# A change to a kernel

A Trainium2 kernel in Tile. Each change is traced through the code before it is run; then its result is given, and at the end why.

## The inputs

From the reference program:

~~~python
D_MODEL = 1024
BATCH = 1
SEQ = 256
DEPTH = 2
CHUNK = 64
Q_BLOCK = 128
N_BRANCH = 3
BRANCH_W = D_MODEL
EPS = 1e-6
FOX_HD = 64
FOX_HEADS = BRANCH_W // FOX_HD
SSM_HD = 64
SSM_HEADS = BRANCH_W // SSM_HD
SSM_W = SSM_HEADS * SSM_HD
SSM_GROUPS = 4
SSM_STATE = 128
SSM_CONV_K = 4
SSM_CONV_DIM = SSM_W + 2 * SSM_GROUPS * SSM_STATE
DIFF_HD = 64
DIFF_HEADS = BRANCH_W // (2 * DIFF_HD)
DIFF_QK_W = DIFF_HEADS * 2 * DIFF_HD
DIFF_V_W = DIFF_HEADS * 2 * DIFF_HD
ROPE_THETA = 500000.0
ROT_DIM = DIFF_HD // 4
SPLIT_SIZES = (
    BRANCH_W, BRANCH_W, BRANCH_W, FOX_HEADS, BRANCH_W,
    SSM_W, SSM_CONV_DIM, SSM_HEADS,
    DIFF_QK_W, DIFF_QK_W, DIFF_V_W, DIFF_V_W,
    N_BRANCH * D_MODEL,
)
N_IN = sum(SPLIT_SIZES)
kernel_name = 'hybrid_fox_ssd_diffattn_streaming'
_drawn_inputs = setup_inputs
def setup_inputs(seed: int = 0) -> dict:
    key = jax.random.key(seed)
    ks = jax.random.split(key, 16)
    f32 = jnp.float32
    x = jax.random.normal(ks[0], (BATCH, SEQ, D_MODEL), f32)
    norm_w = 1.0 + 0.02 * jax.random.normal(ks[1], (DEPTH, D_MODEL), f32)
    w_in = jax.random.normal(ks[2], (DEPTH, D_MODEL, N_IN), f32) * D_MODEL ** -0.5
    b_forget = jax.random.uniform(ks[3], (DEPTH, FOX_HEADS), f32, minval=1.0, maxval=4.0)
    conv_w = jax.random.normal(ks[4], (DEPTH, SSM_CONV_K, SSM_CONV_DIM), f32) * SSM_CONV_K ** -0.5
    conv_b = 0.01 * jax.random.normal(ks[5], (DEPTH, SSM_CONV_DIM), f32)
    dt0 = jnp.exp(jax.random.uniform(ks[6], (DEPTH, SSM_HEADS), f32,
                                     minval=math.log(1e-3), maxval=math.log(1e-1)))
    dt_bias = dt0 + jnp.log(-jnp.expm1(-dt0))
    a_log = jnp.log(jax.random.uniform(ks[7], (DEPTH, SSM_HEADS), f32, minval=1.0, maxval=16.0))
    d_skip = 1.0 + 0.02 * jax.random.normal(ks[8], (DEPTH, SSM_HEADS), f32)
    ssm_norm_w = 1.0 + 0.02 * jax.random.normal(ks[9], (DEPTH, SSM_W), f32)
    diff_lambda = 0.1 * jax.random.normal(ks[10], (DEPTH, 4, DIFF_HD), f32)
    subln_w = 1.0 + 0.02 * jax.random.normal(ks[11], (DEPTH, 2 * DIFF_HD), f32)
    w_branch = jax.random.normal(ks[12], (DEPTH, N_BRANCH, BRANCH_W, D_MODEL), f32) * BRANCH_W ** -0.5
    w_out = jax.random.normal(ks[13], (DEPTH, D_MODEL, D_MODEL), f32) * D_MODEL ** -0.5
    final_norm_w = 1.0 + 0.02 * jax.random.normal(ks[14], (D_MODEL,), f32)
    return {'x': x, 'norm_w': norm_w, 'w_in': w_in, 'b_forget': b_forget, 'conv_w': conv_w,
            'conv_b': conv_b, 'dt_bias': dt_bias, 'a_log': a_log, 'd_skip': d_skip,
            'ssm_norm_w': ssm_norm_w, 'diff_lambda': diff_lambda, 'subln_w': subln_w,
            'w_branch': w_branch, 'w_out': w_out, 'final_norm_w': final_norm_w}
def setup_inputs(seed=0):
    import zlib
    import numpy as np
    out = dict(_drawn_inputs(seed))
    spreads = {}
    factors = {'conv_b': 5.626,
     'd_skip': 6.725,
     'ssm_norm_w': 4.139,
     'diff_lambda': 4.025,
     'subln_w': 8.0,
     'final_norm_w': 2.873}
    for name, (base, spread) in spreads.items():
        noise = np.random.default_rng([zlib.crc32(name.encode()), seed]).standard_normal(out[name].shape)
        drawn = base * np.exp(spread * noise) if base else spread * noise
        out[name] = jnp.asarray(drawn.astype(out[name].dtype))
    for name, factor in factors.items():
        out[name] = (out[name] * factor).astype(out[name].dtype)
    return out
~~~

## The kernel

This version passes the check below.

~~~python
import math
from contextlib import ExitStack
import numpy as np
import concourse.bass as bass
import concourse.tile as tile
from concourse import mybir
from concourse.masks import make_identity
from concourse._compat import with_exitstack
F32 = mybir.dt.float32
F32R = mybir.dt.float32r
AF = mybir.ActivationFunctionType
ALU = mybir.AluOpType
AX = mybir.AxisListType
P = 128
D = 1024
T = 256
DEPTH = 2
EPS = 1e-6
NEG = -1.0e30
BIG = 3.0e38
KT = D // P
UNITS = 4
KU = KT // UNITS
FQ, FK, FV, FF, FG = 0, 1024, 2048, 3072, 3088
SZ, SX, SB, SC, SDT = 4112, 5136, 6160, 6672, 7184
DQ, DK, DV, DG, MG = 7200, 8224, 9248, 10272, 11296
BUDGET = 3.0
URGENT = 3000
WARM = 24
BEHIND = 1
ACTSQ = (2, 4)
def rope_tables():
    pos = np.arange(T, dtype=np.float32)
    inv = np.float32(500000.0) ** (-np.arange(0, 16, 2, dtype=np.float32) / np.float32(16))
    ang = (pos[:, None] * inv[None, :]).astype(np.float32)
    c, s = np.cos(ang).T, np.sin(ang).T
    cos = np.tile(np.concatenate([c, c]), (8, 1))
    sin = np.tile(np.concatenate([-s, s]), (8, 1))
    return np.ascontiguousarray(np.stack([cos, sin], axis=1).astype(np.float32))
def chunk_list():
    names = []
    names += [("fv0", [("w", FV, 512)]), ("fv1", [("w", FV + 512, 272)]),
              ("fv2", [("w", FV + 784, 240), ("w", FF, 16), ("w", SDT, 16)])]
    col = dict(fq0=FQ, fk0=FK, fg0=FG, fq1=FQ + 512, fk1=FK + 512, fg1=FG + 512,
               sB=SB, sC=SC, sx0=SX, sx1=SX + 512, sz0=SZ, sz1=SZ + 512,
               dq0=DQ, dk0=DK, dv0=DV, dv1=DV + 512, dq1=DQ + 512, dk1=DK + 512, dg0=DG, dg1=DG + 512)
    col.update({f"mg{n}{c}": MG + n * D + 512 * c for n in range(3) for c in range(2)})
    order = ["fq0", "fk0", "fg0", "fq1", "fk1", "fg1", "sB", "sC", "sx0", "sx1", "mg00", "mg01", "wb00", "wb01",
             "sz0", "sz1", "dq0", "dk0", "dv0", "dv1", "dq1", "dk1", "dg0", "dg1",
             "mg10", "mg11", "wb10", "wb11", "mg20", "mg21", "wb20", "wb21", "wo0", "wo1"]
    for k in order:
        if k in col:
            names.append((k, [("w", col[k], 512)]))
        elif k[:2] == "wb":
            names.append((k, [("b" + k[2], 512 * int(k[3]), 512)]))
        else:
            names.append((k, [("o", 512 * int(k[2]), 512)]))
    out, off = [], 0
    for l in range(DEPTH):
        for k, parts in names:
            n = sum(p[2] for p in parts)
            out.append((l, k, parts, off, n))
            off += D * n
    return out, off
def pack_weights(w_in, w_branch, w_out):
    chunks, total = chunk_list()
    flat = np.empty(total, w_in.dtype)
    for l, k, parts, off, n in chunks:
        src = []
        for t, c, m in parts:
            a = w_in[l] if t == "w" else w_out[l] if t == "o" else w_branch[l, int(t[1])]
            src.append(a[:, c:c + m])
        a = np.concatenate(src, axis=1) if len(src) > 1 else src[0]
        flat[off:off + D * n] = a.reshape(UNITS, KU, P, n).transpose(0, 2, 1, 3).reshape(-1)
    return flat
def pack_small(conv_w, conv_b, ssm_norm_w, subln_w):
    rows = np.concatenate([conv_w.reshape(DEPTH, 64, P), conv_b.reshape(DEPTH, 16, P),
                           ssm_norm_w.reshape(DEPTH, 8, P), subln_w.reshape(DEPTH, 1, P)], axis=1)
    return np.ascontiguousarray(rows.transpose(0, 2, 1))
@with_exitstack
def trunk(ctx: ExitStack, tc: tile.TileContext, x, norm_w, weights, small, vectors,
          final_norm_w, rope_t, out):
    nc = tc.nc
    V, S, G, PE = nc.vector, nc.scalar, nc.gpsimd, nc.tensor
    const = ctx.enter_context(tc.tile_pool(name="const", bufs=1))
    wraw = ctx.enter_context(tc.tile_pool(name="wraw", bufs=4))
    wsp = ctx.enter_context(tc.tile_pool(name="wsp", bufs=8))
    ap = ctx.enter_context(tc.tile_pool(name="ap", bufs=20))
    sp = ctx.enter_context(tc.tile_pool(name="sp", bufs=5))
    tp = ctx.enter_context(tc.tile_pool(name="tp", bufs=2))
    sm = ctx.enter_context(tc.tile_pool(name="sm", bufs=2))
    dr = ctx.enter_context(tc.tile_pool(name="dr", bufs=1, space=bass.MemoryType.DRAM))
    pp = ctx.enter_context(tc.tile_pool(name="pp", bufs=3, space=bass.MemoryType.PSUM))
    pq = ctx.enter_context(tc.tile_pool(name="pq", bufs=3, space=bass.MemoryType.PSUM))
    pt = ctx.enter_context(tc.tile_pool(name="pt", bufs=2, space=bass.MemoryType.PSUM))
    SMALL = nc.sync
    def a4(shape=None):
        return ap.tile(shape or [P, 4, 256], F32, name="a4")
    def halves():
        return tuple([ap.tile([P, 4, 256], F32R, name="a4") for _ in range(2)] for _ in range(2))
    def at(half, kt):
        return half[kt // 4][:, kt % 4, :]
    def bank(pool, name):
        return pool.tile([P, 512], F32, name=name)
    ident = const.tile([P, P], F32, name="ident")
    upper = const.tile([P, P], F32, name="upper")
    ones = const.tile([P, P], F32, name="ones")
    bmask = const.tile([P, 384], F32, name="bmask")
    mhalf = const.tile([P, 8], F32, name="mhalf")
    rot = const.tile([P, 2, T], F32, name="rot")
    def constants():
        make_identity(nc, ident)
        G.memset(ones, 1.0)
        G.memset(upper, 1.0)
        G.affine_select(out=upper, in_=upper, pattern=[[1, P]], compare_op=ALU.is_ge,
                        fill=0.0, base=0, channel_multiplier=-1)
        G.memset(bmask, 0.0)
        G.memset(bmask[0:64, 64:P], NEG)
        G.memset(bmask[0:64, 320:384], NEG)
        G.memset(mhalf, -0.5)
    par = [dict() for _ in range(DEPTH)]
    def load_params(l):
        d = par[l]
        lam_init = 0.8 - 0.6 * math.exp(-0.3 * l)
        pT = const.tile([P, 89], F32, name=f"pT{l}")
        nc.sync.dma_start(pT, small[l])
        br = const.tile([P, 320], F32, name=f"br{l}")
        nc.sync.dma_start(br, vectors[l].partition_broadcast(P))
        V.tensor_scalar(out=pT[:, 0:80], in0=pT[:, 0:80], scalar1=0.5, scalar2=None, op0=ALU.mult)
        V.tensor_scalar(out=pT[:, 88:89], in0=pT[:, 88:89], scalar1=0.5 * (1.0 - lam_init),
                        scalar2=None, op0=ALU.mult)
        d["conv"] = lambda j, k: pT[:, k * 16 + j:k * 16 + j + 1]
        d["convb"] = lambda j: pT[:, 64 + j:65 + j]
        d["snw"] = lambda j: pT[:, 80 + j:81 + j]
        d["subln"] = pT[:, 88:89]
        d["bias"] = br[:, 0:32]
        S.activation(out=br[:, 32:48], in_=br[:, 32:48], func=AF.Exp)
        d["ea"] = br[:, 32:48]
        d["dskip"] = br[:, 48:64]
        lv = br[:, 64:320].rearrange("p (a d) -> p a d", d=64)
        ls = const.tile([P, 2], F32, name=f"ls{l}")
        V.tensor_tensor(out=lv[:, 0::2, :], in0=lv[:, 0::2, :], in1=lv[:, 1::2, :], op=ALU.mult)
        V.tensor_reduce(out=ls, in_=lv[:, 0::2, :], axis=AX.X, op=ALU.add)
        S.activation(out=ls, in_=ls, func=AF.Exp)
        nlam = const.tile([P, 1], F32, name=f"nlam{l}")
        V.tensor_tensor(out=nlam, in0=ls[:, 1:2], in1=ls[:, 0:1], op=ALU.subtract)
        V.tensor_scalar(out=nlam, in0=nlam, scalar1=-lam_init, scalar2=None, op0=ALU.add)
        d["nlam"] = nlam
    def rstd_of(ss, n, eps, width):
        r = sm.tile([P, 8], F32, name="rstd")
        V.tensor_scalar(out=r[:, 0:width], in0=ss, scalar1=1.0 / n, scalar2=eps,
                        op0=ALU.mult, op1=ALU.add)
        G.tensor_tensor(out=r[:, 0:width], in0=r[:, 0:width], in1=mhalf[:, 0:width], op=ALU.pow)
        return r
    def split_bank(ps, hi, lo, scale=None):
        if scale is None:
            return (S.copy(out=hi, in_=ps),
                    V.tensor_tensor(out=lo, in0=ps, in1=hi.bitcast(F32), op=ALU.subtract))
        else:
            S.activation(out=hi, in_=ps, func=AF.Copy, scale=scale)
            V.scalar_tensor_tensor(out=lo, in0=ps, scalar=scale, in1=hi.bitcast(F32),
                                   op0=ALU.mult, op1=ALU.subtract)
    def split_rows(src, hi, lo, tt, c):
        ps = bank(pt, "pt")
        for j in range(4):
            PE.transpose(ps[:, j * P:(j + 1) * P],
                         src[:, (4 * c + j) * P:(4 * c + j + 1) * P], ident)
        ts = slice(tt * P, (tt + 1) * P)
        return split_bank(ps.rearrange("p (j t) -> p j t", t=P), hi[c][:, :, ts], lo[c][:, :, ts])
    def norm_scale(ss):
        V.tensor_reduce(out=ss[:, 0:1], in_=ss, axis=AX.X, op=ALU.add)
        return rstd_of(ss[:, 0:1], D, EPS, 1)
    def norm_apply(xt, xs, r, wb, c):
        cs = slice(512 * c, 512 * c + 512)
        V.scalar_tensor_tensor(out=xs[:, cs], in0=xt[:, cs], scalar=r[:, 0:1], in1=wb[:, cs],
                               op0=ALU.mult, op1=ALU.mult)
    chunks, _ = chunk_list()
    def load_chunk(off, total, after=None, behind=()):
        units = []
        for u in range(UNITS):
            raw = wraw.tile([P, KU * 512], F32, name="raw")[:, 0:KU * total]
            o = off + u * KU * P * total
            ins = nc.sync.dma_start(raw, weights[o:o + KU * P * total].rearrange("(p f) -> p f", p=P)).ins
            if u == BEHIND:
                for late in behind:
                    tc.add_manual_dep(late, ins.name, mybir.DependencyInfo(
                        mybir.DependencyClass.NoSync, mybir.DependencyReason.DATA), reason="order")
            hi = wsp.tile([P, KU * 512], F32R, name="whi")[:, 0:KU * total]
            lo = wsp.tile([P, KU * 512], F32R, name="wlo")[:, 0:KU * total]
            with ExitStack() as es:
                if u > 0 and after:
                    for ins in after:
                        es.enter_context(tc.issue_after(ins))
                S.copy(out=hi, in_=raw)
                V.tensor_tensor(out=lo, in0=raw, in1=hi.bitcast(F32), op=ALU.subtract)
            units.append(tuple(t.rearrange("p (k n) -> p k n", k=KU) for t in (hi, lo)))
        return units, total
    ORDER = [(u, k, i) for u in range(UNITS) for k in range(KU) for i in range(3)]
    EARLY = [(u, k, i) for u, i in ((0, 0), (0, 1), (0, 2), (1, 0), (1, 2), (1, 1),
                                    (2, 0), (2, 2), (2, 1), (3, 0), (3, 2), (3, 1)) for k in range(KU)]
    def bform(ch, act, tt, order=ORDER):
        units, n = ch
        ahi, alo = act
        ps = bank(pp, "pp")
        for u, k, i in order:
            whi, wlo = units[u]
            kt = u * KU + k
            ts = slice(tt * P, (tt + 1) * P)
            a, w = ((ahi, whi), (ahi, wlo), (alo, whi))[i]
            PE.matmul(ps[:, 0:n], lhsT=at(a, kt)[:, ts], rhs=w[:, k, 0:n],
                      start=((u, k, i) == order[0]), stop=((u, k, i) == order[-1]))
        return ps
    def aform(ch, act, jj):
        units, n = ch
        ahi, alo = act
        ps = bank(pp, "pp")
        for u in range(UNITS):
            whi, wlo = units[u]
            for k in range(KU):
                kt = u * KU + k
                for j in range(2):
                    c0 = (2 * jj + j) * P
                    for i, (w, a) in enumerate(((whi, ahi), (whi, alo), (wlo, ahi))):
                        PE.matmul(ps[:, j * T:(j + 1) * T], lhsT=w[:, k, c0:c0 + P], rhs=at(a, kt),
                                  start=(kt == 0 and j == 0 and i == 0), stop=(kt == KT - 1 and j == 1 and i == 2))
        return ps
    scr_x = dr.tile([2, P, D], F32, name="scr_x")
    L = [dict() for _ in range(DEPTH)]
    def make_h(l, tt, xt, xs, ss, gap):
        st = L[l]
        if tt == 0:
            st["hT"] = halves()
        with tc.high_priority(URGENT):
            r = norm_scale(ss)
            for c in range(2):
                norm_apply(xt, xs, r, st["nwb"], c)
        yield gap
        with tc.high_priority(URGENT):
            for c in range(2):
                st["split"] = split_rows(xs, st["hT"][0], st["hT"][1], tt, c)
        st[f"h{tt}"] = True
    def load_nwb(l):
        wb = a4([P, D])
        nc.sync.dma_start(wb, norm_w[l].partition_broadcast(P))
        L[l]["nwb"] = wb
    jobs = []
    slot = [0]
    def start_job(gen, *args):
        jobs.append([gen(*args), slot[0]])
    def pump(budget):
        slot[0] += 1
        i = 0
        while i < len(jobs):
            gen, ready = jobs[i]
            if ready > slot[0]:
                i += 1
                continue
            if budget <= 0 and not (len(jobs[i]) > 2):
                i += 1
                continue
            try:
                r = next(gen)
            except StopIteration:
                jobs.pop(i)
                continue
            if r == "wait":
                pass
            else:
                gap, cost = r if isinstance(r, tuple) else (r, 0.0)
                jobs[i][1] = slot[0] + gap
                budget -= cost
            i += 1
        return budget
    def need(l, *names):
        while any(k not in L[l] for k in names):
            yield "wait"
    def small_chain(l, ps_by_tt):
        st, pr = L[l], par[l]
        v = sm.tile([P, 2, 32], F32, name="sc_v", bufs=1)
        for tt in range(2):
            V.tensor_tensor(out=v[:, tt, :], in0=ps_by_tt[tt], in1=pr["bias"], op=ALU.add)
        V.tensor_scalar(out=v[:, :, 0:16], in0=v[:, :, 0:16], scalar1=-1.0, scalar2=None, op0=ALU.mult)
        m = sm.tile([P, 2, 32], F32, name="sc_m", bufs=1)
        V.scalar_tensor_tensor(out=m, in0=v, scalar=-1.0, in1=v, op0=ALU.mult, op1=ALU.min)
        S.activation(out=m, in_=m, func=AF.Exp)
        s = sm.tile([P, 2, 32], F32, name="sc_s", bufs=1)
        V.tensor_scalar(out=s, in0=m, scalar1=2.0, scalar2=None, op0=ALU.add)
        V.reciprocal(out=s, in_=s)
        V.tensor_tensor(out=s, in0=s, in1=m, op=ALU.mult)
        q = sm.tile([P, 2, 32], F32, name="sc_q", bufs=1)
        V.tensor_tensor(out=q, in0=s, in1=s, op=ALU.mult)
        p = sm.tile([P, 2, 32], F32, name="sc_p", bufs=1)
        V.tensor_scalar(out=p, in0=q, scalar1=2.0 / 15, scalar2=None, op0=ALU.mult)
        for c in (13, 11, 9, 7, 5, 3):
            V.scalar_tensor_tensor(out=p, in0=p, scalar=2.0 / c, in1=q, op0=ALU.add, op1=ALU.mult)
        V.scalar_tensor_tensor(out=p, in0=p, scalar=2.0, in1=s, op0=ALU.add, op1=ALU.mult)
        lm = sm.tile([P, 2, 32], F32, name="sc_l")
        V.scalar_tensor_tensor(out=lm, in0=v, scalar=0.0, in1=p, op0=ALU.max, op1=ALU.add)
        dt = sm.tile([P, 2, 16], F32, name="sc_dt")
        V.tensor_copy(dt, lm[:, :, 16:32])
        for tt in range(2):
            V.scalar_tensor_tensor(out=lm[:, tt, 16:32], in0=lm[:, tt, 16:32], scalar=-1.0,
                                   in1=pr["ea"], op0=ALU.mult, op1=ALU.mult)
        yield 2, 1.5
        ps = bank(pq, "pq")
        for tt in range(2):
            PE.matmul(ps[:, tt * 16:(tt + 1) * 16], lhsT=upper, rhs=lm[:, tt, 16:32],
                      start=True, stop=True)
        acs = sm.tile([P, 2, 16], F32, name="sc_acs")
        V.tensor_copy(acs, ps[:, 0:32].rearrange("p (t h) -> p t h", h=16))
        pf = bank(pq, "pq")
        PE.matmul(pf[0:32, 0:P], lhsT=lm[:, 0, :], rhs=upper, start=True, stop=True)
        PE.matmul(pf[0:32, P:T], lhsT=lm[:, 1, :], rhs=upper, start=True, stop=False)
        PE.matmul(pf[0:16, P:T], lhsT=lm[:, 0, 0:16], rhs=ones, start=False, stop=True)
        cum = sm.tile([32, T], F32, name="sc_cum", bufs=1)
        V.tensor_copy(cum, pf[0:32, 0:T])
        V.tensor_scalar(out=cum[0:16], in0=cum[0:16], scalar1=8.0, scalar2=None, op0=ALU.mult)
        scr = dr.tile([32, T], F32, name=f"scr{l}")
        SMALL.dma_start(scr, cum)
        st.update(dt=dt, acs=acs, scr=scr)
    SPANS = ((0, slice(0, P)), (1, slice(P, 384)))
    LOH, HIH = slice(0, 64), slice(64, P)
    def stack_q(src, dst):
        for q, main, rest in zip(dst, (LOH, HIH), (HIH, LOH)):
            S.copy(out=q[main], in_=src[main])
            V.tensor_tensor(out=q[rest], in0=src[main], in1=q[main].bitcast(F32), op=ALU.subtract)
    def stack_k(src, dst, klo):
        khi = tp.tile([P, 2, T], F32R, name="khi", bufs=1)
        S.copy(out=khi, in_=src)
        for k, main, rest in zip(dst, (LOH, HIH), (HIH, LOH)):
            S.copy(out=k[main], in_=src[main])
            S.copy(out=k[rest], in_=src[main])
        V.tensor_tensor(out=klo, in0=src, in1=khi.bitcast(F32), op=ALU.subtract)
    def split_qk(key, src, tiles, jj):
        d = [t[:, 2 * jj:2 * jj + 2, :] for t in tiles]
        if key[1] == "q":
            stack_q(src, d)
        else:
            stack_k(src, d[0:2], d[2])
    def f4():
        return ap.tile([P, 4, 256], F32R, name="a4")
    def scores(st, pre, c, j, i, sc, bias, nm, rs):
        q, k, kl = st[f"{pre}q{c}"][i], st[f"{pre}k{c}"][i], st[f"{pre}k{c}"][2]
        r = HIH if i else LOH
        ps = bank(pq, "pq")
        for o, qs, n in ((0, slice(0, P), P), (P, slice(P, T), T)):
            PE.matmul(ps[:, o:o + n], lhsT=q[:, j, qs], rhs=k[:, j, 0:n], start=True, stop=False)
            PE.matmul(ps[:, o:o + n], lhsT=q[r, j, qs], rhs=kl[r, j, 0:n], start=False, stop=True)
        for t, sl in SPANS:
            V.tensor_tensor_reduce(out=sc[:, sl], in0=ps[:, sl], in1=bias[:, sl], scale=-0.125, scalar=BIG,
                                   op0=ALU.add, op1=ALU.min, accum_out=nm[:, t:t + 1])
        for t, sl in SPANS:
            S.activation(out=sc[:, sl], in_=sc[:, sl], func=AF.Exp, scale=-1.0,
                         bias=nm[:, t:t + 1], accum_out=rs[:, t:t + 1])
    def fox(l):
        st = L[l]
        yhi, ylo = halves()
        st["_yA"] = [(yhi, ylo), 0]
        for b in range(8):
            start_job(fox_pair, l, b, yhi, ylo)
    def fox_pair(l, b, yhi, ylo):
        st = L[l]
        c, j = b // 4, b % 4
        yield from need(l, "scr")
        sc = sp.tile([P, 2, 384], F32, name="sc")
        rows = st["scr"][2 * b:2 * b + 2, :]
        SMALL.dma_start(sc[:, :, 0:P], rows[:, 0:P].partition_broadcast(P))
        SMALL.dma_start(sc[:, :, P:384], rows.partition_broadcast(P))
        for i in (0, 2):
            v = sc[:, :, i * P:(i + 1) * P]
            G.affine_select(out=v, in_=v, pattern=[[0, 2], [-1, P]], compare_op=ALU.is_ge,
                            fill=NEG, base=0, channel_multiplier=1)
        yield 1, 0.0
        yield from need(l, f"fq{c}", f"fk{c}")
        nm = sm.tile([P, 2, 2], F32, name="nm")
        rs = sm.tile([P, 2, 2], F32, name="rs")
        for i in range(2):
            scores(st, "f", c, j, i, sc[:, i, :], sc[:, i, :], nm[:, i, :], rs[:, i, :])
        ri = sm.tile([P, 2, 2], F32, name="ri")
        V.reciprocal(out=ri, in_=rs)
        V.tensor_scalar(out=ri, in0=ri, scalar1=0.5, scalar2=None, op0=ALU.mult)
        for i in range(2):
            for t, sl in SPANS:
                V.tensor_scalar(out=sc[:, i, sl], in0=sc[:, i, sl], scalar1=ri[:, i, t:t + 1],
                                scalar2=None, op0=ALU.mult)
        yield 2, 2.2
        yield from need(l, "fv", f"fg{c}")
        pTs = []
        for i in range(2):
            ps = bank(pq, "pq")
            for t in range(3):
                PE.transpose(ps[:, t * P:(t + 1) * P], sc[:, i, t * P:(t + 1) * P], ident)
            pT = tp.tile([P, 384], F32, name="pT", bufs=3)
            S.copy(out=pT, in_=ps[:, 0:384])
            pTs.append(pT)
        yield 1, 0.0
        po = bank(pt, "pt")
        for i in range(2):
            h = 2 * b + i
            r = slice(64 * i, 64 * i + 64)
            v0, v1 = st["fv"]
            PE.matmul(po[r, 0:T], lhsT=v0[:, h * 64:(h + 1) * 64], rhs=pTs[i][:, 0:T],
                      start=True, stop=False)
            PE.matmul(po[r, P:T], lhsT=v1[:, h * 64:(h + 1) * 64], rhs=pTs[i][:, T:384],
                      start=False, stop=True)
        yt = sc[:, 0, 0:T]
        V.tensor_tensor(out=yt, in0=po[:, 0:T], in1=st[f"fg{c}"][:, j, :], op=ALU.mult)
        S.copy(out=at(yhi, b), in_=yt)
        V.tensor_tensor(out=at(ylo, b), in0=yt, in1=at(yhi, b).bitcast(F32), op=ALU.subtract)
        st["_yA"][1] += 1
        if st["_yA"][1] == 8:
            st["yA"] = st["_yA"][0]
        yield 1, 0.75
    def conv_tile(l, u, xc, j):
        pr = par[l]
        S.activation(out=xc, in_=u, func=AF.Identity, scale=pr["conv"](j, 3), bias=pr["convb"](j))
        for k in (2, 1, 0):
            s = 3 - k
            V.scalar_tensor_tensor(out=xc[:, s:T], in0=u[:, 0:T - s], scalar=pr["conv"](j, k),
                                   in1=xc[:, s:T], op0=ALU.mult, op1=ALU.add)
    def ssd(l):
        st = L[l]
        st["_s"] = dict(n=0)
        start_job(ssd_cb, l)
        for c in range(2):
            for tt in range(2):
                start_job(ssd_x, l, c, tt)
        for g in range(4):
            start_job(ssd_group, l, g)
        for tt in range(2):
            start_job(ssd_norm, l, tt)
    def ssd_cb(l):
        st = L[l]
        yield from need(l, "sB", "sC")
        yield 1
        bT, cT = st["sB"], st["sC"]
        cb = []
        for gp in range(2):
            ps = bank(pq, "pq")
            for i in range(2):
                for b in range(2):
                    o = (2 * i + b) * P
                    PE.matmul(ps[:, o:o + P], lhsT=bT[:, 2 * gp + i, b * P:(b + 1) * P],
                              rhs=cT[:, 2 * gp + i, b * P:(b + 1) * P], start=True, stop=True)
            m = sm.tile([P, 4, P], F32, name="cb")
            V.tensor_tensor(out=m, in0=ps.rearrange("p (a b) -> p a b", b=P),
                            in1=upper.unsqueeze(1).broadcast_to([P, 4, P]), op=ALU.mult)
            cb.append(m)
        ps = bank(pt, "pt")
        for g in range(4):
            PE.transpose(ps[:, g * P:(g + 1) * P], bT[:, g, 0:P], ident)
        btok = sm.tile([P, 512], F32, name="btok", bufs=1)
        S.copy(out=btok, in_=ps)
        e1 = sm.tile([P, 16], F32, name="e1")
        S.activation(out=e1, in_=st["acs"][:, 1, :], func=AF.Exp)
        st.update(cb=cb, btok=btok, e1=e1)
        yield 1, 1.2
    def ssd_x(l, c, tt):
        st, pr = L[l], par[l]
        yield from need(l, f"sx{c}", "dt")
        yield 1
        xc = st[f"sx{c}"]
        if c == 0:
            st[f"xdt{tt}"] = a4([P, D])
            st[f"ys{tt}"] = a4([P, D])
        xdt, y = st[f"xdt{tt}"], st[f"ys{tt}"]
        ps = bank(pt, "pt")
        for j in range(4):
            PE.transpose(ps[:, j * P:(j + 1) * P], xc[:, j, tt * P:(tt + 1) * P], ident)
        p3 = ps.rearrange("p (h d) -> p h d", d=64)
        hs = slice(8 * c, 8 * c + 8)
        o3 = lambda t: t[:, 512 * c:512 * c + 512].rearrange("p (h d) -> p h d", d=64)
        V.tensor_tensor(out=o3(xdt), in0=p3,
                        in1=st["dt"][:, tt, hs].unsqueeze(2).broadcast_to([P, 8, 64]), op=ALU.mult)
        V.tensor_tensor(out=o3(y), in0=p3,
                        in1=pr["dskip"][:, hs].unsqueeze(2).broadcast_to([P, 8, 64]), op=ALU.mult)
        st[f"x{c}{tt}"] = True
        yield 1, 1.2
    def ssd_group(l, g):
        st = L[l]
        c = g // 2
        yield from need(l, "acs", "cb", f"x{c}0", f"x{c}1")
        acs = st["acs"]
        dc = a4()
        SMALL.dma_start(dc, st["scr"][16 + 4 * g:20 + 4 * g, :].partition_broadcast(P))
        yield 1
        if g == 0:
            st["xdd"] = a4([P, D])
            st["st0"] = a4([P, D])
        xdd, st0 = st["xdd"], st["st0"]
        xdt = [st["xdt0"], st["xdt1"]]
        y = [st["ys0"], st["ys1"]]
        ds = sm.tile([P, 4], F32, name="ds")
        V.tensor_tensor(out=ds, in0=dc[:, :, P - 1], in1=acs[:, 0, 4 * g:4 * g + 4], op=ALU.subtract)
        S.activation(out=ds, in_=ds, func=AF.Exp)
        gs = slice(256 * g, 256 * g + 256)
        for i in range(4):
            for b in range(2):
                bs = slice(b * P, (b + 1) * P)
                V.tensor_scalar(out=dc[:, i, bs], in0=dc[:, i, bs],
                                scalar1=acs[:, b, 4 * g + i:4 * g + i + 1], scalar2=0.0,
                                op0=ALU.subtract, op1=ALU.min)
        S.activation(out=dc, in_=dc, func=AF.Exp)
        V.tensor_tensor(out=xdd[:, gs].rearrange("p (h d) -> p h d", d=64),
                        in0=xdt[0][:, gs].rearrange("p (h d) -> p h d", d=64),
                        in1=ds.unsqueeze(2).broadcast_to([P, 4, 64]), op=ALU.mult)
        V.tensor_tensor(out=dc, in0=dc,
                        in1=st["cb"][c][:, 2 * (g % 2):2 * (g % 2) + 2, :].rearrange("p b k -> p (b k)")
                        .unsqueeze(1).broadcast_to([P, 4, 256]), op=ALU.mult)
        yield 2, 3.2
        ps = bank(pt, "pt")
        PE.matmul(ps[:, 0:256], lhsT=st["btok"][:, g * P:(g + 1) * P], rhs=xdd[:, gs], start=True, stop=True)
        S.copy(out=st0[:, gs], in_=ps[:, 0:256])
        ps = bank(pq, "pq")
        for b in range(2):
            for i in range(4):
                h = 4 * g + i
                PE.matmul(ps[:, b * 256 + i * 64:b * 256 + (i + 1) * 64],
                          lhsT=dc[:, i, b * P:(b + 1) * P], rhs=xdt[b][:, h * 64:(h + 1) * 64],
                          start=True, stop=True)
        for b in range(2):
            V.tensor_tensor(out=y[b][:, gs], in0=y[b][:, gs], in1=ps[:, b * 256:(b + 1) * 256], op=ALU.add)
        yield 1, 0.7
        ps = bank(pq, "pq")
        PE.matmul(ps[:, 0:256], lhsT=st["sC"][:, g, P:T], rhs=st0[:, gs], start=True, stop=True)
        tmp = xdd[:, gs]
        V.tensor_tensor(out=tmp.rearrange("p (h d) -> p h d", d=64),
                        in0=ps[:, 0:256].rearrange("p (h d) -> p h d", d=64),
                        in1=st["e1"][:, 4 * g:4 * g + 4].unsqueeze(2).broadcast_to([P, 4, 64]), op=ALU.mult)
        V.tensor_tensor(out=y[1][:, gs], in0=y[1][:, gs], in1=tmp, op=ALU.add)
        st["_s"]["n"] += 1
        if st["_s"]["n"] == 4:
            st["ysd"] = True
        yield 1, 0.7
    def ssd_norm(l, tt):
        st = L[l]
        yield from need(l, "ysd", f"sz{tt}")
        y = st[f"ys{tt}"]
        V.tensor_tensor(out=y, in0=y, in1=st[f"sz{tt}"], op=ALU.mult)
        ss = sm.tile([P, 4], F32, name="ss4")
        for g in range(4):
            gs = slice(256 * g, 256 * g + 256)
            S.activation(out=st["xdt0"][:, gs], in_=y[:, gs], func=AF.Square, accum_out=ss[:, g:g + 1])
        r = rstd_of(ss, 256, 4.0 * EPS, 4)
        yield 1, 1.2
        for g in range(4):
            gs = slice(256 * g, 256 * g + 256)
            V.tensor_scalar(out=y[:, gs], in0=y[:, gs], scalar1=r[:, g:g + 1], scalar2=None, op0=ALU.mult)
        yield 1, 0.8
        if tt == 1:
            start_job(transposed, l, "yB", [st["ys0"], st["ys1"]], lambda j: par[l]["snw"](j))
    def transposed(l, name, y, scale):
        yield 1
        yhi, ylo = halves()
        for j2 in range(4):
            ps = bank(pt, "pt")
            for i in range(2):
                j = 2 * j2 + i
                for tt in range(2):
                    PE.transpose(ps[:, i * T + tt * P:i * T + (tt + 1) * P], y[tt][:, j * P:(j + 1) * P], ident)
            for i in range(2):
                j = 2 * j2 + i
                split_bank(ps[:, i * T:(i + 1) * T], at(yhi, j), at(ylo, j), scale(j))
            if j2 == 3:
                L[l][name] = (yhi, ylo)
            if j2 % 2:
                yield (1, 1.6)
    swap = [i ^ 8 for i in range(32)]
    def rope(l, c):
        st = L[l]
        q, k = st[f"_dq{c}"], st[f"_dk{c}"]
        rp = tp.tile([P, 2, T], F32, name="rp", bufs=1)
        views = []
        for hp_ in range(2):
            for t, src in enumerate((q, k)):
                for m in range(2):
                    b0 = 64 * hp_ + 32 * t + 16 * m
                    views.append((rp[b0:b0 + 16], src[64 * m:64 * m + 16, 2 * hp_:2 * hp_ + 2, :]))
        for d_, s_ in views:
            SMALL.dma_start(d_, s_)
        yield 1
        sw = tp.tile([P, 2, T], F32, name="sw")
        V.stream_shuffle(out=sw, in_=rp, mask=swap)
        V.tensor_tensor(out=sw, in0=sw, in1=rot[:, 1, :].unsqueeze(1).broadcast_to([P, 2, T]), op=ALU.mult)
        V.tensor_tensor(out=rp, in0=rp, in1=rot[:, 0, :].unsqueeze(1).broadcast_to([P, 2, T]), op=ALU.mult)
        V.tensor_tensor(out=rp, in0=rp, in1=sw, op=ALU.add)
        for d_, s_ in views:
            SMALL.dma_start(s_, d_)
        yield 1, 2.4
        for key, src in ((f"dq{c}", q), (f"dk{c}", k)):
            tiles = [f4() for _ in range(2 if key[1] == "q" else 3)]
            for jj in range(2):
                split_qk(key, src[:, 2 * jj:2 * jj + 2, :], tiles, jj)
            st[key] = tiles
            yield 1, 1.2 if key[1] == "k" else 2.4
    def diff(l):
        L[l]["_d"] = 0
        for h in range(8):
            start_job(diff_head, l, h)
    def diff_head(l, h):
        st, pr = L[l], par[l]
        c, j = h // 4, h % 4
        yield from need(l, f"dq{c}", f"dk{c}")
        sc = sp.tile([P, 2, 384], F32, name="sc")
        nm = sm.tile([P, 2, 2], F32, name="dnm")
        rs = sm.tile([P, 2, 2], F32, name="drs")
        for i in range(2):
            scores(st, "d", c, j, i, sc[:, i, :], bmask, nm[:, i, :], rs[:, i, :])
        ri = sm.tile([P, 2, 2], F32, name="dri")
        V.reciprocal(out=ri, in_=rs)
        V.tensor_scalar(out=ri[:, 1, :], in0=ri[:, 1, :], scalar1=pr["nlam"], scalar2=None, op0=ALU.mult)
        for t, sl in SPANS:
            V.tensor_scalar(out=sc[:, 1, sl], in0=sc[:, 1, sl], scalar1=ri[:, 1, t:t + 1], scalar2=None,
                            op0=ALU.mult)
            V.scalar_tensor_tensor(out=sc[:, 0, sl], in0=sc[:, 0, sl], scalar=ri[:, 0, t:t + 1],
                                   in1=sc[:, 1, sl], op0=ALU.mult, op1=ALU.add)
        yield 2, 2.3
        yield from need(l, "dv", "dg")
        if "yd0" not in st:
            st["yd0"], st["yd1"] = a4([P, D]), a4([P, D])
        ps = bank(pq, "pq")
        for t in range(3):
            PE.transpose(ps[:, t * P:(t + 1) * P], sc[:, 0, t * P:(t + 1) * P], ident)
        pT = tp.tile([P, 384], F32, name="pT", bufs=3)
        S.copy(out=pT, in_=ps[:, 0:384])
        yield 1, 0.0
        v0, v1 = st["dv"]
        po = bank(pt, "pt")
        hs = slice(h * P, (h + 1) * P)
        PE.matmul(po[:, 0:P], lhsT=pT[:, 0:P], rhs=v0[:, hs], start=True, stop=True)
        PE.matmul(po[:, P:T], lhsT=pT[:, P:T], rhs=v0[:, hs], start=True, stop=False)
        PE.matmul(po[:, P:T], lhsT=pT[:, T:384], rhs=v1[:, hs], start=False, stop=True)
        ss = sm.tile([P, 2], F32, name="ss2")
        junk = sc[:, 1, 0:P]
        for tt in range(2):
            S.activation(out=junk, in_=po[:, tt * P:(tt + 1) * P], func=AF.Square, accum_out=ss[:, tt:tt + 1])
        r = rstd_of(ss, P, EPS, 2)
        for tt in range(2):
            V.scalar_tensor_tensor(out=st[f"yd{tt}"][:, hs], in0=po[:, tt * P:(tt + 1) * P],
                                   scalar=r[:, tt:tt + 1], in1=st["dg"][tt][:, hs],
                                   op0=ALU.mult, op1=ALU.mult)
        st["_d"] += 1
        yield 1, 0.5
        if st["_d"] == 8 and "_dt" not in st:
            st["_dt"] = True
            start_job(transposed, l, "yC", [st["yd0"], st["yd1"]], lambda j: pr["subln"])
    def plan(l):
        st = L[l]
        items = []
        def put(t, c0, ps, n):
            S.copy(out=t[:, c0:c0 + n], in_=ps[:, 0:n])
        def two(key):
            if key not in st:
                st[key] = [a4([P, D]) for _ in range(2)]
            return st[key]
        def v_evac(key, c0, n, last, extra=None):
            def f(tt, ps):
                put(two("_" + key)[tt], c0, ps, n)
                if extra:
                    extra(tt, ps)
                if last and tt == 1:
                    st[key] = st["_" + key]
            return f
        def fv_small(tt, ps):
            st.setdefault("_sm", {})[tt] = ps
            if tt == 1:
                start_job(small_chain, l, [st["_sm"][t][:, 240:272] for t in range(2)])
        def gate_evac(key, c0, last):
            def f(tt, ps):
                t = two("_" + key)[tt][:, c0:c0 + 512]
                S.activation(out=t, in_=ps, func=AF.Tanh, scale=0.5)
                V.scalar_tensor_tensor(out=t, in0=t, scalar=1.0, in1=ps, op0=ALU.add, op1=ALU.mult)
                if last and tt == 1:
                    st[key] = st["_" + key]
                    for i in range(2):
                        st[f"{key}{i}"] = st[key][i]
            return f
        def mg_evac(nb, c):
            def f(jj, ps):
                if jj == 0:
                    st[f"mg{nb}{c}"] = a4()
                S.activation(out=st[f"mg{nb}{c}"][:, 2 * jj:2 * jj + 2, :],
                             in_=ps.rearrange("p (a t) -> p a t", t=T), func=AF.Tanh, scale=0.5)
            return f
        def t_evac(key):
            def f(jj, ps):
                if jj == 0:
                    st["_" + key] = [f4() for _ in range(2 if key[1] == "q" else 3)]
                split_qk(key, ps.rearrange("p (a t) -> p a t", t=T), st["_" + key], jj)
                if jj == 1:
                    st[key] = st["_" + key]
            return f
        def r_evac(key):
            def f(jj, ps):
                if jj == 0:
                    st["_" + key] = a4()
                S.copy(out=st["_" + key][:, 2 * jj:2 * jj + 2, :], in_=ps.rearrange("p (a t) -> p a t", t=T))
                if jj == 1 and key[:2] == "dk":
                    start_job(rope, l, int(key[2]))
            return f
        def g_evac(key):
            def f(jj, ps):
                if jj == 0:
                    st["_" + key] = a4()
                t = st["_" + key][:, 2 * jj:2 * jj + 2, :]
                p3 = ps.rearrange("p (a t) -> p a t", t=T)
                S.activation(out=t, in_=p3, func=AF.Tanh, scale=0.5)
                V.scalar_tensor_tensor(out=t, in0=t, scalar=1.0, in1=p3, op0=ALU.add, op1=ALU.mult)
                if jj == 1:
                    st[key] = st["_" + key]
            return f
        def c_evac(key, j0):
            def f(jj, ps):
                if jj == 0:
                    st["_" + key] = a4()
                t = st["_" + key]
                u = tp.tile([P, 2, T], F32, name="sw")
                S.copy(out=u, in_=ps.rearrange("p (a t) -> p a t", t=T))
                for i in range(2):
                    conv_tile(l, u[:, i, :], t[:, 2 * jj + i, :], j0 + 2 * jj + i)
                sl = t[:, 2 * jj:2 * jj + 2, :]
                S.activation(out=u, in_=sl, func=AF.Tanh)
                V.scalar_tensor_tensor(out=sl, in0=u, scalar=1.0, in1=sl, op0=ALU.add, op1=ALU.mult)
                if jj == 1:
                    st[key] = t
            return f
        def wb_evac(nb, c):
            def f(jj, ps):
                js = slice(2 * jj, 2 * jj + 2)
                p3 = ps.rearrange("p (a t) -> p a t", t=T)
                t = st[f"mg{nb}{c}"][:, js, :]
                if nb == 0 and jj == 0:
                    st[f"m{c}"] = st[f"mg{nb}{c}"]
                m = st[f"m{c}"][:, js, :]
                V.scalar_tensor_tensor(out=t, in0=t, scalar=1.0, in1=p3, op0=ALU.add, op1=ALU.mult)
                if nb > 0:
                    V.tensor_tensor(out=m, in0=m, in1=t, op=ALU.add)
                if nb == 2:
                    if jj == 0 and c == 0:
                        st["mT"] = halves()
                    hi, lo = (z[c][:, js, :] for z in st["mT"])
                    S.copy(out=hi, in_=m)
                    V.tensor_tensor(out=lo, in0=m, in1=hi.bitcast(F32), op=ALU.subtract)
            return f
        def wo_evac(c):
            def f(tt, ps):
                cs = slice(512 * c, 512 * c + 512)
                xr = st["xres"][tt]
                if c == 0:
                    st[f"xs{tt}"] = (a4([P, D]), sm.tile([P, 4], F32, name="ss"))
                xs, ss = st[f"xs{tt}"]
                last = l + 1 == DEPTH
                with tc.high_priority(URGENT):
                    for q in range(2):
                        qs = slice(512 * c + 256 * q, 512 * c + 256 * q + 256)
                        V.scalar_tensor_tensor(out=xr[:, qs], in0=ps[:, 256 * q:256 * q + 256], scalar=0.5,
                                               in1=xr[:, qs], op0=ALU.mult, op1=ALU.add)
                        S.activation(out=xs[:, qs], in_=xr[:, qs], func=AF.Square,
                                     accum_out=ss[:, 2 * c + q:2 * c + q + 1])
                if c == 1 and not last:
                    SMALL.dma_start(scr_x[tt], xr)
                    start_job(make_h, l + 1, tt, xr, xs, ss, 1)
                if c == 1 and last:
                    with tc.high_priority(URGENT):
                        xw = a4([P, D])[:, 0:512]
                        V.tensor_tensor(out=xw, in0=xr[:, cs], in1=st["fw"][:, cs], op=ALU.mult)
                        r = norm_scale(ss)
                        S.activation(out=xs[:, cs], in_=xw, func=AF.Copy, scale=r[:, 0:1])
                        norm_apply(xr, xs, r, st["fw"], 0)
                        for cc in range(2):
                            oc = slice(512 * cc, 512 * cc + 512)
                            nc.sync.dma_start(out[0, tt * P:(tt + 1) * P, oc], xs[:, oc])
            return f
        def start(gen):
            return lambda: gen(l)
        def h():
            return st["hT"]
        def A(key, ev, pre=None, act=h, wait=None):
            items.append(dict(kind="A", n=1, act=act, evac=[ev], pre=pre, wait=wait, l=l, key=key))
        def B(key, evs, act=h, pre=None, wait=None):
            items.append(dict(kind="B", n=len(evs), act=act, evac=evs, pre=pre, wait=wait, l=l, key=key))
        B("fv0", [v_evac("fv", 0, 512, False), v_evac("fv", 512, 272, False)])
        B("fv2", [v_evac("fv", 784, 240, True, fv_small)])
        A("fq0", t_evac("fq0"), pre=start(fox))
        A("fk0", t_evac("fk0"))
        A("fg0", g_evac("fg0"))
        A("fq1", t_evac("fq1"))
        A("fk1", t_evac("fk1"))
        A("fg1", g_evac("fg1"))
        A("sB", c_evac("sB", 8), pre=start(ssd))
        A("sC", c_evac("sC", 12))
        A("sx0", c_evac("sx0", 0))
        A("sx1", c_evac("sx1", 4))
        def mgroup(nb):
            for c in range(2):
                A(f"mg{nb}{c}", mg_evac(nb, c))
        def wgroup(nb, key):
            for c in range(2):
                A(f"wb{nb}{c}", wb_evac(nb, c), act=lambda: st[key], wait=key)
        mgroup(0)
        wgroup(0, "yA")
        for c in range(2):
            B(f"sz{c}", [gate_evac("sz", 512 * c, c == 1)])
        A("dq0", r_evac("dq0"), pre=start(diff))
        A("dk0", r_evac("dk0"))
        for c in range(2):
            B(f"dv{c}", [v_evac("dv", 512 * c, 512, c == 1)])
        A("dq1", r_evac("dq1"))
        A("dk1", r_evac("dk1"))
        for c in range(2):
            B(f"dg{c}", [gate_evac("dg", 512 * c, c == 1)])
        mgroup(1)
        wgroup(1, "yB")
        mgroup(2)
        def load_res():
            st["xres"] = [a4([P, D]) for _ in range(2)]
            for tt in range(2):
                src = x[0, tt * P:(tt + 1) * P, :] if l == 0 else scr_x[tt]
                nc.sync.dma_start(st["xres"][tt], src)
            if l + 1 < DEPTH:
                load_nwb(l + 1)
            else:
                st["fw"] = a4([P, D])
                nc.sync.dma_start(st["fw"], final_norm_w.partition_broadcast(P))
        for c in range(2):
            A(f"wb2{c}", wb_evac(2, c), act=lambda: st["yC"], wait="yC", pre=load_res if c else None)
        B("wo0", [wo_evac(0), wo_evac(1)], act=lambda: st["mT"])
        return items
    items = plan(0) + plan(1)
    queue = list(chunks)
    loaded = []
    def prefetch(n, after=None, behind=()):
        while queue and n > 0:
            l_, k_, _, off, m = queue.pop(0)
            loaded.append((l_, k_, load_chunk(off, m, after, behind)))
            n -= 1
    constants()
    xt = [a4([P, D]) for _ in range(2)]
    def load_x(tt):
        for c in range(2):
            cs = slice(512 * c, 512 * c + 512)
            yield nc.sync.dma_start(xt[tt][:, cs], x[0, tt * P:(tt + 1) * P, cs]).ins
    warm = bank(pq, "pq")
    for i in range(WARM):
        PE.transpose(warm[:, (i % 4) * P:(i % 4 + 1) * P], ident, ident)
    list(load_x(0))
    load_nwb(0)
    x1 = list(load_x(1))
    for tt in range(2):
        xs, ss = a4([P, D]), sm.tile([P, 4], F32, name="ss")
        with tc.high_priority(URGENT):
            for q in range(4):
                qs = slice(256 * q, 256 * q + 256)
                if q < ACTSQ[tt]:
                    S.activation(out=xs[:, qs], in_=xt[tt][:, qs], func=AF.Square, accum_out=ss[:, q:q + 1])
                else:
                    V.tensor_tensor_reduce(out=xs[:, qs], in0=xt[tt][:, qs], in1=xt[tt][:, qs], scale=1.0,
                                           scalar=0.0, op0=ALU.mult, op1=ALU.add, accum_out=ss[:, q:q + 1])
        g = make_h(0, tt, xt[tt], xs, ss, 1)
        next(g)
        if tt == 0:
            for _ in g:
                pass
            prefetch(1, [i.ins for i in L[0]["split"]], x1)
            prefetch(1)
        else:
            jobs.append([g, 1])
    for idx, it in enumerate(items):
        if it["key"] == "dq0" and it["l"] == 0:
            with tc.issue_after(L[0]["split"][0].ins), tc.issue_after(L[0]["split"][1].ins):
                load_params(1)
            nc.sync.dma_start(rot, rope_t)
        if it["pre"]:
            it["pre"]()
        l = it["l"]
        if it["wait"]:
            n = 0
            while it["wait"] not in L[l]:
                assert jobs
                pump(100.0)
                n += 1
            if n > 1:
                print("forced", l, it["key"], n)
        prefetch(it["n"])
        got = [loaded.pop(0) for _ in range(it["n"])]
        assert got[0][:2] == (l, it["key"]), (got[0][:2], it["key"])
        if idx == 0:
            ch, act = got[0][2], it["act"]()
            it["evac"][0](0, bform(ch, act, 0, EARLY))
            while "h1" not in L[0]:
                pump(BUDGET)
            it["evac"][0](1, bform(ch, act, 1))
            pump(BUDGET)
            got, it["evac"] = got[1:], it["evac"][1:]
            with tc.issue_after(L[0]["split"][0].ins), tc.issue_after(L[0]["split"][1].ins):
                load_params(0)
        for s in range(2):
            for (_, _, ch), ev in zip(got, it["evac"]):
                if it["kind"] == "A":
                    ev(s, aform(ch, it["act"](), s))
                else:
                    if "h1" not in L[l] and s == 1:
                        pump(0.0)
                        assert "h1" in L[l]
                    ev(s, bform(ch, it["act"](), s))
                pump(BUDGET)
    while jobs:
        pump(100.0)
def kernel(x, norm_w, w_in, b_forget, conv_w, conv_b, dt_bias, a_log, d_skip, ssm_norm_w, diff_lambda,
           subln_w, w_branch, w_out, final_norm_w):
    import concourse.bacc as bacc
    from concourse.bass_utils import run_bass_kernel_spmd
    g = np.ascontiguousarray
    vectors = np.concatenate([b_forget, dt_bias, a_log, d_skip, np.reshape(diff_lambda, (DEPTH, 256))], axis=1)
    named = [("x", x), ("norm_w", norm_w),
             ("weights", pack_weights(np.asarray(w_in), np.asarray(w_branch), np.asarray(w_out))),
             ("small", pack_small(*(np.asarray(a) for a in (conv_w, conv_b, ssm_norm_w, subln_w)))),
             ("vectors", vectors), ("final_norm_w", final_norm_w), ("rope", rope_tables())]
    nc = bacc.Bacc("TRN2", target_bir_lowering=False, num_devices=1)
    arrays, args = {}, []
    for name, a in named:
        a = g(a)
        arrays[f"in_{name}_dram"] = a
        args.append(nc.dram_tensor(f"in_{name}_dram", a.shape, mybir.dt.from_np(a.dtype),
                                   kind="ExternalInput").ap())
    args.append(nc.dram_tensor("out_0_dram", (1, T, D), F32, kind="ExternalOutput").ap())
    with tile.TileContext(nc, schedule_with_timeline_sim=True) as tc:
        trunk(tc, *args)
    r = run_bass_kernel_spmd(nc, [arrays], core_ids=[0])
    return r.results[0]["out_0_dram"]
~~~

## The check

Each version is built for the chip and then run in the instruction-level simulator with its race detector on. The run must end, and the outputs must be finite and agree with the reference within bounds. A version can fail by a data race, a semaphore race, a deadlock, NaN or inf, wrong values, a read of memory that it has not written, or a refusal by the build. The simulator fills memory that was never written with NaN and refuses most reads of bytes that still belong to an earlier tile. Tile gives a tile its slot at its first write; tiles of one tag take their slots in the order in which the code first writes them, while other ready work may be reordered; a deadlock over slots is found when the kernel is built.

## Change 1, to the kernel above

~~~diff
--- before.py
+++ after.py
@@ -46,7 +46,7 @@
                dq0=DQ, dk0=DK, dv0=DV, dv1=DV + 512, dq1=DQ + 512, dk1=DK + 512, dg0=DG, dg1=DG + 512)
     col.update({f"mg{n}{c}": MG + n * D + 512 * c for n in range(3) for c in range(2)})
     order = ["fq0", "fk0", "fg0", "fq1", "fk1", "fg1", "sB", "sC", "sx0", "sx1", "mg00", "mg01", "wb00", "wb01",
-             "sz0", "sz1", "dq0", "dk0", "dv0", "dv1", "dq1", "dk1", "dg0", "dg1",
+             "sz0", "sz1", "dq0", "dk0", "dv0", "dv1", "dg0", "dg1", "dq1", "dk1",
              "mg10", "mg11", "wb10", "wb11", "mg20", "mg21", "wb20", "wb21", "wo0", "wo1"]
     for k in order:
         if k in col:
@@ -324,28 +324,26 @@
         for q, main, rest in zip(dst, (LOH, HIH), (HIH, LOH)):
             S.copy(out=q[main], in_=src[main])
             V.tensor_tensor(out=q[rest], in0=src[main], in1=q[main].bitcast(F32), op=ALU.subtract)
-    def stack_k(src, dst, klo):
-        khi = tp.tile([P, 2, T], F32R, name="khi", bufs=1)
-        S.copy(out=khi, in_=src)
-        for k, main, rest in zip(dst, (LOH, HIH), (HIH, LOH)):
+    def stack_k(src, dst, dlo):
+        for k, kl, main, rest in zip(dst, dlo, (LOH, HIH), (HIH, LOH)):
             S.copy(out=k[main], in_=src[main])
+            V.tensor_tensor(out=kl[main], in0=src[main], in1=k[main].bitcast(F32), op=ALU.subtract)
             S.copy(out=k[rest], in_=src[main])
-        V.tensor_tensor(out=klo, in0=src, in1=khi.bitcast(F32), op=ALU.subtract)
+            S.copy(out=kl[rest], in_=kl[main].bitcast(F32))
     def split_qk(key, src, tiles, jj):
         d = [t[:, 2 * jj:2 * jj + 2, :] for t in tiles]
         if key[1] == "q":
             stack_q(src, d)
         else:
-            stack_k(src, d[0:2], d[2])
+            stack_k(src, d[0:2], d[2:4])
     def f4():
         return ap.tile([P, 4, 256], F32R, name="a4")
     def scores(st, pre, c, j, i, sc, bias, nm, rs):
-        q, k, kl = st[f"{pre}q{c}"][i], st[f"{pre}k{c}"][i], st[f"{pre}k{c}"][2]
-        r = HIH if i else LOH
+        q, k, kl = st[f"{pre}q{c}"][i], st[f"{pre}k{c}"][i], st[f"{pre}k{c}"][2 + i]
         ps = bank(pq, "pq")
         for o, qs, n in ((0, slice(0, P), P), (P, slice(P, T), T)):
             PE.matmul(ps[:, o:o + n], lhsT=q[:, j, qs], rhs=k[:, j, 0:n], start=True, stop=False)
-            PE.matmul(ps[:, o:o + n], lhsT=q[r, j, qs], rhs=kl[r, j, 0:n], start=False, stop=True)
+            PE.matmul(ps[:, o:o + n], lhsT=q[:, j, qs], rhs=kl[:, j, 0:n], start=False, stop=True)
         for t, sl in SPANS:
             V.tensor_tensor_reduce(out=sc[:, sl], in0=ps[:, sl], in1=bias[:, sl], scale=-0.125, scalar=BIG,
                                    op0=ALU.add, op1=ALU.min, accum_out=nm[:, t:t + 1])
@@ -588,7 +586,7 @@
             SMALL.dma_start(s_, d_)
         yield 1, 2.4
         for key, src in ((f"dq{c}", q), (f"dk{c}", k)):
-            tiles = [f4() for _ in range(2 if key[1] == "q" else 3)]
+            tiles = [f4() for _ in range(2 if key[1] == "q" else 4)]
             for jj in range(2):
                 split_qk(key, src[:, 2 * jj:2 * jj + 2, :], tiles, jj)
             st[key] = tiles
@@ -685,7 +683,7 @@
         def t_evac(key):
             def f(jj, ps):
                 if jj == 0:
-                    st["_" + key] = [f4() for _ in range(2 if key[1] == "q" else 3)]
+                    st["_" + key] = [f4() for _ in range(2 if key[1] == "q" else 4)]
                 split_qk(key, ps.rearrange("p (a t) -> p a t", t=T), st["_" + key], jj)
                 if jj == 1:
                     st[key] = st["_" + key]
@@ -805,10 +803,10 @@
         A("dk0", r_evac("dk0"))
         for c in range(2):
             B(f"dv{c}", [v_evac("dv", 512 * c, 512, c == 1)])
+        for c in range(2):
+            B(f"dg{c}", [gate_evac("dg", 512 * c, c == 1)])
         A("dq1", r_evac("dq1"))
         A("dk1", r_evac("dk1"))
-        for c in range(2):
-            B(f"dg{c}", [gate_evac("dg", 512 * c, c == 1)])
         mgroup(1)
         wgroup(1, "yB")
         mgroup(2)
~~~

### Trace

1. Hunks in order.
- `order`: `dg0`, `dg1` move before `dq1`, `dk1`. This touches the packed weight offsets.
- `stack_k`: `khi` (pool `tp`) goes. Each head gets its own low tile `kl`, written by VectorE on `main` and copied by ScalarE to `rest`.
- `split_qk`: passes `d[2:4]`.
- `scores`: `kl` is tile `2 + i`. The second matmul contracts 128 partitions instead of 64, into the same `pq` bank.
- `rope` and `t_evac`: 4 `f4()` tiles per k instead of 3, tag `a4`, `bufs=20`.
- `plan`: the `dg` items move before `dq1`, `dk1`.

2. Do chunks and items still agree? Both now run dq0, dk0, dv0, dv1, dg0, dg1, dq1, dk1, mg10, one chunk per item. `pack_weights` and `trunk` both call `chunk_list()`, so `assert got[0][:2] == (l, it["key"])` holds and the offsets match.

3. Who writes `kl` before `scores` reads `kl[:, j, 0:n]`? For i=0, partitions 0:64 of tile 2 come from the VectorE subtract and 64:128 from `S.copy(out=kl[rest], ...)`. For i=1, tile 3 is the mirror. jj=0 covers j 0:2 and jj=1 covers j 2:4. `st[key]` is published only after jj=1, in both `t_evac` and `rope`. Every byte read has a writer.

4. Values, head 0. The q tile holds qhi on rows 0:64 and qlo on rows 64:128. The k tile holds khi on both halves, `kl` holds klo on both. Matmul one gives qhi·khi + qlo·khi, matmul two gives qhi·klo + qlo·klo. The sum is q·k, the old sum plus the tiny lo·lo term. Head 1 swaps halves in all three tiles alike. The flags are unchanged: the group at o=0 ends before `start=True` at o=128, and the Trainium skill, "PSUM — Partial Sum Buffer", says such a start clears bits and leaves data.

5. Operand legality. The subtract reads `src[main]` and `k[main]`, both starting at partition 0 or both at 64. In `rope` both are in SBUF, and the Trainium skill, "VectorE: DVE Perf Modes", asks two SBUF inputs to start in one quadrant, which they do. In `t_evac` only one input is PSUM. The new ScalarE copy reads an F32 view and writes F32R 64 partitions away, the form of `S.copy(out=k[rest], in_=src[main])` beside it. A value already rounded to F32R is not changed by the copy. The chain `k[main]` → `kl[main]` → `kl[rest]` is ordinary tile dataflow. Removing `khi` drops only its own slot wait and frees 2 KiB per partition.

6. `a4` count in the fox phase. Let s be the pump after `fv2` tt=1.
- s+2: `scr` is set.
- s+4, s+5: pairs 0–3 run `scores`, the last reads of fq0 and fk0. Live before that: hT 4 + fv 2 + fq0 2 + fk0 4 + fg0 1 = 13.
- s+7, s+8: pairs 0–3 finish and write two yA tiles.
- fk1: hT 4 + fv 2 + yA 2 + fq1 2 + fk1 4 = 14, then 15 with fg1.
That leaves five slots spare.

7. `a4` count, first diff half. The SSD phase is untouched: `ysd` at s+27, `ssd_norm` at s+32 and s+33, yB written at s+35 and s+36. The base is hT 4 + m0, m1 2 + yB 4 = 10.
- s+36: `_dq0`, `_dk0` give 12.
- s+38: dv 2 and dq0 2 give 16; `_dq0` frees, 15.
- s+39: four k tiles give 19; `_dk0` frees, 18.
- s+40: heads 0 and 1 score.
- s+41: the first dg tile gives 19; heads 2 and 3 score and six tiles free, 13.
- s+42: the second dg tile gives 14.
The peak of 19 fits in 20.

8. At s+44 `dg` is set, and heads 0–3 each take a `pT` with `bufs=3`. Does the fourth block? `pT` of head 0 is read only by its three `po` matmuls, which need a `pt` bank and dv, neither tied to head 3. The fourth copy is delayed and then runs.

9. `a4` count, second diff half.
- s+45: `_dq1` gives 15; `yd0`, `yd1` give 17.
- s+47: `_dk1` gives 18.
- s+49: `mg10` gives 19.
- s+50: `rope` splits q. `dq1[0]` is the 20th tile and `dq1[1]` the 21st.
`_dq1` cannot free until `dq1[1]` is written. Can any other tile free without a later `a4` allocation? hT waits for mg21, dv, dg and yd wait for heads 4–7, and yB waits for wb11, whose evacuation needs `mg11`. The remaining candidate is `mg10`.

10. `mg10` is last read in `wb_evac(1, 0)` at `V.tensor_tensor(out=m, in0=m, in1=t, op=ALU.add)`. That evacuation allocates no `a4` tile for nb=1. It needs the wb10 matmuls.
- `pp` has 3 banks, taken in code order: mg11 jj0, mg11 jj1, wb10 jj0, wb10 jj1. The two mg11 banks stay held, since `mg11` has no slot. The bank of mg10 jj1 is evacuated into the live `mg10`, so one bank is left, and it serves wb10 jj0 and then jj1.
- `whi` and `wlo` have 8 slots each: mg11 takes 4 and wb10 takes 4 once mg10's units free.
- yB has been complete since s+36.
So wb10 is ready work that can run ahead, `mg10` frees, and `dq1[1]` gets its slot. The margin is one PSUM bank.

11. After that. `_dq1` frees: 10 + dv 2 + dg 2 + yd 2 + `_dk1` 1 + dq1 2 = 19. `mg11` is next in write order and makes 20. The four k tiles of s+51 then wait. `mg11` is evacuated, both `pp` banks return, and wb11 runs with weight slots freed by the mg11 matmuls. That releases `mg11` and four yB tiles, 15. The k tiles give 19 and `_dk1` frees, 18. Heads 4–7 score using `sc` and `pq`, with no new `a4` tile, and six tiles free, 12. Layer 1 repeats this: `xr` goes to `scr_x`, and `xs` and `nwb` end with `make_h`.

12. Weighing. Ordering, coverage, legality and values all close on printed lines. The one real danger is a slot deadlock at `dq1[1]`, where code order asks for 21 of 20 `a4` slots. It closes through the last read of `mg10` in `wb_evac`, which is reachable by reordering with the third `pp` bank and no new `a4` tile. The riskiest new access is `kl[:, j, 0:n]` over all 128 partitions, closed by `S.copy(out=kl[rest], in_=kl[main].bitcast(F32))`. The forecast is a pass, with a deadlock found at build as the likeliest failure should the count be one higher.

Verdict before the run: it passes the check (chance of passing: 68 in 100).

### Result

The version passed the check. It also gave the right result on a Trainium2 chip.

## Why change 1 passed

A near version deadlocked:

~~~text
DeadlockException: Deadlock detected!
Tile a4_4284 (needed by I-4290, InstTensorTensor from kernel.py::330) is waiting for a slot of tag 'a4' (without tag= or offset=, a tile's tag is its name) of pool 'ap' (bufs=20); all of that tag's slots are held by a4_144, a4_145, a4_146, a4_147, a4_2504, a4_2675, a4_3460, a4_3461, a4_3462, a4_3463, a4_3608, a4_3609, a4_4066, a4_4176, a4_4177, a4_4220, a4_4221, a4_4281, a4_4282, a4_4283.
Tile pt_4509 (needed by I-4510, InstMatmult from kernel.py::628) is waiting for a slot of tag 'pt' (without tag= or offset=, a tile's tag is its name) of pool 'pt' (bufs=2); all of that tag's slots are held by pt_4485, pt_4497.
[cut]
~~~

From that version to this one:

~~~diff
--- before.py
+++ after.py
@@ -46,6 +46,6 @@
                dq0=DQ, dk0=DK, dv0=DV, dv1=DV + 512, dq1=DQ + 512, dk1=DK + 512, dg0=DG, dg1=DG + 512)
     col.update({f"mg{n}{c}": MG + n * D + 512 * c for n in range(3) for c in range(2)})
-    order = ["fq0", "fk0", "fg0", "sB", "sC", "fq1", "fk1", "fg1", "sx0", "sx1", "mg00", "mg01", "wb00", "wb01",
-             "sz0", "sz1", "dq0", "dk0", "dv0", "dv1", "dq1", "dk1", "dg0", "dg1",
+    order = ["fq0", "fk0", "fg0", "fq1", "fk1", "fg1", "sB", "sC", "sx0", "sx1", "mg00", "mg01", "wb00", "wb01",
+             "sz0", "sz1", "dq0", "dk0", "dv0", "dv1", "dg0", "dg1", "dq1", "dk1",
              "mg10", "mg11", "wb10", "wb11", "mg20", "mg21", "wb20", "wb21", "wo0", "wo1"]
     for k in order:
@@ -783,9 +783,9 @@
         A("fk0", t_evac("fk0"))
         A("fg0", g_evac("fg0"))
-        A("sB", c_evac("sB", 8), pre=start(ssd))
-        A("sC", c_evac("sC", 12))
         A("fq1", t_evac("fq1"))
         A("fk1", t_evac("fk1"))
         A("fg1", g_evac("fg1"))
+        A("sB", c_evac("sB", 8), pre=start(ssd))
+        A("sC", c_evac("sC", 12))
         A("sx0", c_evac("sx0", 0))
         A("sx1", c_evac("sx1", 4))
@@ -804,8 +804,8 @@
         for c in range(2):
             B(f"dv{c}", [v_evac("dv", 512 * c, 512, c == 1)])
+        for c in range(2):
+            B(f"dg{c}", [gate_evac("dg", 512 * c, c == 1)])
         A("dq1", r_evac("dq1"))
         A("dk1", r_evac("dk1"))
-        for c in range(2):
-            B(f"dg{c}", [gate_evac("dg", 512 * c, c == 1)])
         mgroup(1)
         wgroup(1, "yB")
~~~

The tight place is tag `a4`, `bufs=20`, once each k takes four tiles. The deciding rule has two halves: slots go out in first-write order, as the check states, and a tile's release waits for all of its accesses.

The near version ran `dq1`, `dk1` before `dg`. At the second `rope`, hT 4, m 2, yB 4, dv 2, `_dk1` 1, dg 2 and dq1 2 make 17, and four k tiles make 21. The 20 holders in the message group the same way. `a4_4284` is the second `kl`: line 330 is the subtract in `stack_k`, and the other three tiles of that split, `a4_4281` to `a4_4283`, already hold slots. `_dk1` waits for that write, while `mg10` and `yd0` come later in write order. The `pt` holders are likely `po` banks waiting for `yd0` and `yd1`. The original kernel also has `dq1`, `dk1` before `dg`, but 17 + 3 = 20 let the split finish. The near version also ran `sB`, `sC` before `fq1`; by this grouping no fox, `sB` or `sC` tile is among the holders, so that move does not enter the count.

Moving `B(f"dg{c}", ...)` ahead delays `rope` by four pumps. `yd0`, `yd1` and `mg10` now precede the q split, and `mg11` precedes the k tiles. Code order still asks for 21 at `dq1[1]`, but `wb_evac` frees `mg10` through the third `pp` bank, then `wb11` frees `mg11` and yB: 15 + 4 = 19. That run-ahead is derived from the code; no run shows the schedule.

The trace in hindsight. Steps 9 to 11 decided it, and their counts recount: 19 live, 21 asked at `dq1[1]`, then 19, 20, 15, 19, 18, 12. The pass settles the doubt of step 12 about a slot deadlock, though not which tile freed first.

Three points rested on a guess or an analogy. Step 5 closed the new copy's legality on "the form of" its neighbour, and asserted without a source that an F32R value survives the copy; the build and the chip result support both. Step 11 gave "no higher than in the old order" without a count. Step 8 omitted that `pt` banks return only after the `yd` writes. The trace never counted four k tiles under the old order.

To carry over. When a change adds tiles to a shared tag near its `bufs`, count live tiles at each first write in code order. Where the count passes the limit, check whether some holder's last access can run without a later tile of that tag and with the PSUM banks still free.
